# A change to a kernel

A Trainium2 kernel in raw Bass. Each change is traced through the code before it is run; then its result is given, and at the end why.

## The inputs

From the reference program:

~~~python
D_MODEL = 1024
BATCH = 1
SEQ = 256
DEPTH = 1
D_MIX = D_MODEL
D_POOL = D_MIX // 2
D_ATTN = D_MIX - D_POOL
POOL_WINDOWS = (2, 4, 8, 16)
N_POOL_GROUPS = len(POOL_WINDOWS)
POOL_GROUP_DIM = D_POOL // N_POOL_GROUPS
HEAD_DIM = 64
N_HEADS = D_ATTN // HEAD_DIM
DILATION_PAIRS = ((128, 1), (512, 4), (2048, 16))
Q_BLOCK = 128
D_PROJ_IN = D_POOL + 3 * D_ATTN
D_FF = 2816
N_MOD = 9
EPS = 1e-6
DEPTH_2 = 2
N_MIXERS = 2
N_HEADS_2 = D_MODEL // HEAD_DIM
MIX_WIDTH = N_HEADS_2 * HEAD_DIM
N_KV_A = max(1, N_HEADS_2 // 8)
N_KV_B = max(1, N_HEADS_2 // 4)
WINDOW = 128
MOBA_BLOCK = 256
MOBA_TOPK = 3
MOBA_Q_CHUNK = 16
ROPE_THETA = 10000.0
NORM_EPS = 1e-5
NEG = -1e30
N_LAYERS_A = (DEPTH_2 + 1) // 2
N_LAYERS_B = DEPTH_2 // 2
IN_A = 2 * MIX_WIDTH + 2 * N_KV_A * HEAD_DIM
IN_B = 2 * MIX_WIDTH + 2 * N_KV_B * HEAD_DIM
_drawn_inputs = setup_inputs
def setup_inputs(seed=0):
    out = dict(first_inputs(seed))
    for name, value in second_inputs(seed + 1).items():
        if name != "x":
            out[name + "_2"] = value
    return out
def setup_inputs(seed=0):
    import zlib
    import numpy as np
    out = dict(_drawn_inputs(seed))
    spreads = {}
    factors = {'b_ada': 2.69,
     'g_ffn1': 7.367,
     'g_mix': 4.872,
     'pool_scale': 5.284,
     'g_ffn2': 7.279,
     'norm_g_2': 8.0,
     'sinks_a_2': 5.317,
     'final_g_2': 2.943}
    for name, (base, spread) in spreads.items():
        noise = np.random.default_rng([zlib.crc32(name.encode()), seed]).standard_normal(out[name].shape)
        drawn = base * np.exp(spread * noise) if base else spread * noise
        out[name] = jnp.asarray(drawn.astype(out[name].dtype))
    for name, factor in factors.items():
        out[name] = (out[name] * factor).astype(out[name].dtype)
    return out
~~~

## The kernel

This version passes the check below. Parts that the changes do not touch are left out, as marked.

~~~python
from contextlib import ExitStack
import numpy as np
import concourse.bass as bass
from concourse import mybir
F32 = mybir.dt.float32
F32R = mybir.dt.float32r
ALU = mybir.AluOpType
ACT = mybir.ActivationFunctionType
AX_X = mybir.AxisListType.X
P = 128
S = 256
D = 1024
DC = D // P
F = 2816
UC = 256
UNIT = DC * UC
FB = F // UC
# ... lines 18 to 22 left out
MOD_UNITS = 9 * D // UC
MOD_START = 2 * D // UC
SW = 384
C_IDENT, C_ROT, C_DIST, C_MULT, C_WIN, C_CAUSAL = 0, 128, 256, 640, 1024, 1408
C_COS, C_SIN, C_COUNT, C_END = 1792, 2048, 2304, 2368
def shape_constants():
# ... lines 29 to 41 left out
    out[:, C_WIN:C_WIN + SW] = np.where((d >= 0) & (d < 128), 0.0, NEG)
    out[:, C_CAUSAL:C_CAUSAL + SW] = np.where(d >= 0, 0.0, NEG)
# ... lines 44 to 49 left out
        out[:, C_COUNT + 16 * g:C_COUNT + 16 * (g + 1)] = w / np.minimum(np.arange(16) + 1, w)
    return out
MIX_NORM = {"pool": 1, "window": 4, "causal": 5}
# ... lines 53 to 67 stand in the diff
            for i in range(1, 4):
                order += [f"Q{i}", f"TPV{i - 1}", "ROTQ", f"Z{i}", f"SC{i}"]
            order += ["OUTA", "TPV3", "OUTB", "OUT1", "OUT2", "OUT3"]
        for what in order:
# ... lines 72 to 74 left out
            if kind in ("U", "K", "V", "KV", "Q", "Z", "W"):
                st.update(job=True, p=p, first=p == first_job)
# ... lines 77 to 89 left out
            elif kind in ("ROTK", "ROTQ"):
                st.update(r=r, p=p - 1 if kind == "ROTQ" else first_job)
                r += 1
            elif kind == "SC":
                st.update(h=h, local=h - first_head, rots=r, mods=mods, q=q)
# ... lines 95 to 101 stand in the diff
                y += 2
            elif kind in ("OUTA", "OUTB", "OUT"):
                st["u"] = u
                st["first_y"] = first_y
                if kind != "OUTA":
# ... lines 107 to 110 left out
        for st, after in zip(steps, steps[1:]):
            st["next"] = after
        if name == "pool":
            u += 3 * FB
        plans[name] = steps
# ... lines 116 to 126 stand in the diff
    return sum(n not in BY_ROWS for n in range(MOD_START, a + 1))
def slot_before(a):
    return max([n for n in range(MOD_START, a) if ADA_SLOT[n] == ADA_SLOT[a]], default=-1)
START_ORDER = (4, 0, 5, 1, 6, 2, 7, 3)
FFN_UNIT = (0, 3 * FB + 12)
FFN_NORM = (0, 2)
RESIDUAL = {1: 0, 2: 1, 3: 2, 5: 3}
def build(nc, x, c, w_ada, b_ada, g_ffn1, w1_gate, w1_up, w1_down, g_mix, w_in, w_pool, pool_scale, w_out,
          g_ffn2, w2_gate, w2_up, w2_down, g_final, norm_g_2, w_in_a_2, sinks_a_2, w_in_b_2, w_out_2,
          final_g_2, shape_consts, out):
    with ExitStack() as ctx:
        def sb(name, shape, dt=F32):
            return ctx.enter_context(nc.sbuf_tensor(name, shape, dt))
        def sem(name):
            return ctx.enter_context(nc.semaphore(name))
# ... lines 142 to 144 left out
        ada = sb("ada", [P, 2, DC, UC])
        macc = sb("macc", [P, 2, UC])
# ... lines 147 to 156 left out
        hhi = sb("hhi", [P, 2, S], F32R)
        hlo = sb("hlo", [P, 2, S], F32R)
        kraw = sb("kraw", [P, 2, S])
# ... lines 160 to 168 stand in the diff
        yhi = sb("yhi", [P, DC, S], F32R)
        ylo = sb("ylo", [P, DC, S], F32R)
        consts = sb("consts", [P, C_END])
        ones = sb("ones", [P, P])
        wpool = sb("wpool", [P, 4, P])
        biasT = sb("biasT", [P, 72])
        gainT = sb("gainT", [P, 60])
        cpad = sb("cpad", [P, DC, 32])
        mod = sb("mod", [P, 72])
# ... lines 178 to 192 left out
        acc = [ctx.enter_context(nc.psum_tensor(f"acc{i}", [P, 512], F32)) for i in range(4)]
        sc = [ctx.enter_context(nc.psum_tensor(f"sc{i}", [P, 512], F32)) for i in range(2)]
        tp0 = ctx.enter_context(nc.psum_tensor("tp0", [P, 512], F32))
        stat = ctx.enter_context(nc.psum_tensor("stat", [P, 512], F32))
        tp = [tp0, acc[2]]
        rot_ps = sc[0]
# ... lines 199 to 205 stand in the diff
        rope_c, rope_s = tn[:, 0:2], tn[:, 2:4]
# ... lines 207 to 212 stand in the diff
        rotation = consts[:, C_ROT:C_ROT + P]
        cos2 = cos_r.unsqueeze(1).to_broadcast([P, 2, S])
# ... lines 215 to 220 left out
        start_slots = [raw[:, n, :].rearrange("p (c n) -> p c n", c=DC) for n in (1, 2)] + [ada[:, 0], ada[:, 1]]
        ada_at = [ada[:, 0], ada[:, 1], xo[:, :, :].rearrange("p b n -> p (b n)").rearrange("p (c n) -> p c n", c=DC)]
        c_mul = cpad[:, :, 0:1].to_broadcast([P, DC, UC])
# ... lines 224 to 226 left out
        ffn_used = sem("ffn_used")
# ... lines 228 to 234 left out
        row_done = sem("row_done")
# ... lines 236 to 242 left out
        macc_done = sem("macc_done")
        mod_cols = sem("mod_cols")
        mod_done = sem("mod_done")
# ... lines 246 to 322 left out
        def _(sp):
            def load_unit(u, view, add=0, reps=None):
                if u >= NS or reps is not None:
                    sp.wait_ge(lo_done, u - NS + 1 + (3 * reps if reps is not None else 0))
                sp.dma_start(raw[:, u % NS, :].rearrange("p (c n) -> p c n", c=view.shape[1]),
                             view).then_inc(landed[u % NS], 16)
            def load_ada(a, reps=None):
# ... lines 330 to 336 stand in the diff
                    sp.wait_ge(x_t, DC)
                sp.dma_start(ada_at[ADA_SLOT[a]], w_ada_v[:, :, bass.ds(col, UC)]).then_inc(ada_in[ADA_SLOT[a]], 16)
            sp.dma_start(xo[:, :, :], x[0].rearrange("(b p) n -> p b n", p=P)).then_inc(x_in, 16)
            sp.dma_start(consts[:, 0:P], shape_consts[:, 0:P]).then_inc(consts_in, 16)
            sp.dma_start(rowsB[52:60, :], c.rearrange("a (k p) -> (a k) p", p=P)).then_inc(rows_in, 16)
            sp.dma_start(rowsB[0:8, :], g_ffn1.rearrange("a (k p) -> (a k) p", p=P)).then_inc(rows_in, 16)
            sp.dma_start(rowsA, b_ada.rearrange("a (k p) -> (a k) p", p=P)).then_inc(rows_in, 16)
            for n, a in enumerate(START_ORDER):
                if n == 7:
                    load_unit(0, ffn_w[0][0][:, :, 0:UC])
                if n >= 4:
                    sp.wait_ge(row_done, n - 3)
                sp.dma_start(start_slots[n % 4], w_ada_v[:, :, a * UC:(a + 1) * UC]).then_inc(ada0_in[n % 4], 16)
            sp.wait_ge(row_done, 5)
            load_unit(1, ffn_w[0][1][:, :, 0:UC])
            for f in range(2):
                base = FFN_UNIT[f]
                gate, up, down = ffn_w[f]
# ... lines 355 to 360 left out
                if first:
                    sp.wait_ge(row_done, 6)
                    load_unit(2, gate[:, :, UC:2 * UC])
                    load_unit(3, up[:, :, UC:2 * UC])
                    sp.wait_ge(row_done, MOD_START)
                    load_ada(8)
                    load_ada(9)
                    load_unit(4, down[:, 0:2, :])
                for start, end in ((1, 4), (4, FB - 1)) if first else ((0, 4), (4, FB - 1)):
                    with sp.Fori(start, end) as j:
                        u = base + 2
                        load_unit(u, gate[:, :, bass.ds(j * UC + UC, UC)], reps=j)
                        load_unit(u + 1, up[:, :, bass.ds(j * UC + UC, UC)], reps=j)
                        load_unit(u + 2, down[:, bass.ds(j * 2, 2), :], reps=j)
                        if first:
# ... lines 376 to 391 stand in the diff
                            continue
                        n = st["i"] if st["kind"] != "OUTB" else 0
                        if st["kind"] in ("OUTB", "OUT"):
                            load_unit(st["u"], out_w[name][:, :, n * UC:(n + 1) * UC])
                        else:
                            at = first_col[name][st["kind"]] + n * UC
                            load_unit(st["u"], in_w[name][:, :, at:at + UC])
                        for a in ada_after.get(st["u"], ()):
                            load_ada(a)
                if first:
                    sp.dma_start(fgain[:, :], final_g_2.rearrange("(a n) -> a n", a=1).to_broadcast([P, D])
                                 ).then_inc(late_in, 16)
                    sp.dma_start(sinks[:, :], sinks_a_2.to_broadcast([P, 16])).then_inc(late_in, 16)
            for j in range(4):
                sp.wait_ge(res_out, j + 1)
                sp.dma_start(out[0].rearrange("(b p) n -> p b n", p=P)[:, :, j * UC:(j + 1) * UC],
                             xo[:, :, j * UC:(j + 1) * UC]).then_inc(out_sent, 16)
            sp.wait_ge(out_sent, 64)
        @block.gpsimd
        def _(pool):
            steps = [0]
            def link(ins):
                steps[0] += 1
                ins.then_inc(pool_step, 1)
                pool.wait_ge(pool_step, steps[0])
            def product(a, reps=None):
                to = ada[:, ADA_SLOT[a]]
                pool.wait_ge(ada_in[ADA_SLOT[a]], ada_landings(a) + (16 * reps if reps is not None else 0))
                nc.gpsimd.tensor_tensor(to, to, c_mul, ALU.mult).then_inc(prod_done, 1)
            def add_squares(k):
                for m in range(1, 4):
# ... lines 423 to 426 left out
                    nc.gpsimd.tensor_tensor(std[:, :], first, sq[:, m], ALU.add).then_inc(sqs_done, 1)
            nc.gpsimd.memset(ones[:, :], 1.0).then_inc(set_done, 1)
            nc.gpsimd.memset(pw[:, :, :], 0.0).then_inc(set_done, 1)
            nc.gpsimd.memset(cpad[:, :, :], 0.0).then_inc(set_done, 1)
# ... lines 431 to 437 stand in the diff
                    pool.wait_ge(sm_read, h - 1)
                slope = 2.0 ** (-8.0 * (h + 1) / 8)
                link(nc.gpsimd.tensor_scalar(alibi[:, h % 2], consts[:, C_DIST:C_DIST + SW], -slope, None, ALU.mult))
                nc.gpsimd.tensor_tensor(alibi[:, h % 2], alibi[:, h % 2], consts[:, C_MULT:C_MULT + SW],
                                        ALU.add).then_inc(alibi_done, 1)
            def pooling(g):
                src = tmp[:, g]
                own = tmp[:, g, 8:8 + S]
                for i in range(g + 1):
                    to = pw[:, i % 2]
                    link(nc.gpsimd.tensor_tensor(to[:, 8:8 + S], src[:, 8:8 + S], src[:, 8 - 2 ** i:8 - 2 ** i + S],
# ... lines 449 to 461 left out
            pool.wait_ge(hlo_done, FB)
# ... lines 463 to 483 left out
        def _(act):
            def high(u, reps=None, by=None):
# ... lines 486 to 488 left out
                act.wait_ge(landed[u % NS], n + 16 * reps if reps is not None else n)
# ... lines 490 to 523 left out
            def job(st):
# ... lines 525 to 533 left out
                elif kind == "K":
                    to = kd[:, 2 * i:2 * i + 2] if mixer == "pool" else kraw[:, :, :]
# ... lines 536 to 575 left out
            def duplicate(st):
                act.wait_ge(rope_done, st["r"] + 1)
                for half in range(2):
                    for src in range(2):
                        if st["mixer"] == "window":
                            to, of = kd[64 * half:64 * half + 64, src], kraw[64 * src:64 * src + 64, 0]
                        else:
                            to, of = kd[64 * half:64 * half + 64, src::2], kraw[64 * src:64 * src + 64, :]
# ... lines 584 to 601 left out
            def probabilities(st, n):
                h = st["h"] + n
                act.wait_ge(tp_done, h + 1)
                nc.scalar.activation(probT[:, h % 2], tp[h % 2][:, 0:SW], ACT.Copy).then_inc(pt_done, 1)
# ... lines 606 to 663 left out
            def ffn(f):
                base, n0 = FFN_UNIT[f], FB * f
                done = (FB * 3 - 1) * f
                def silu(i, reps=None):
                    add = reps if reps is not None else 0
                    if n0 + i > 0:
                        act.wait_ge(hid_done, n0 + i + add)
                    nc.scalar.activation(silu_g, sc[0][:, :].rearrange("p (b n) -> p b n", b=2),
                                         ACT.Silu).then_inc(silu_done, 1)
                def hidden_high(i, reps=None, buf=0):
                    act.wait_ge(hid_done, n0 + i + 1 + (reps if reps is not None else 0))
                    nc.scalar.activation(hid_hi[buf][:, :, :], hidden, ACT.Copy).then_inc(hhi_done, 1)
                act.wait_ge(ffn_used, done + 1)
                silu(0)
                high(base + 3)
                act.wait_ge(ffn_used, done + 2)
# ... lines 680 to 682 left out
                with act.Fori(0, FB - 2) as j:
                    act.wait_ge(ffn_used, 3 * j + (done + 3))
                    silu(1, reps=j)
                    high(u + 3, reps=j)
                    act.wait_ge(ffn_used, 3 * j + (done + 4))
                    high(u + 4, reps=j)
                    act.wait_ge(ffn_used, 3 * j + (done + 5))
# ... lines 690 to 692 left out
                act.wait_ge(ffn_used, 3 * n + done + 3)
                silu(n + 1)
                high(u + 3 * n + 3)
                act.wait_ge(ffn_used, 3 * n + done + 4)
                hidden_high(n + 1, buf=1)
                high(u + 3 * n + 4)
                act.wait_ge(ffn_used, 3 * n + done + 5)
# ... lines 700 to 707 left out
            for at, g in ((8, g_mix), (16, g_ffn2), (32, norm_g_2), (48, pool_scale)):
                rows = g.rearrange("a (k p) -> (a k) p", p=P)
                act.dma_start(rowsB[at:at + rows.shape[0], :], rows).then_inc(rows_in, 16)
# ... lines 711 to 752 left out
        def _(dve):
            steps = [0]
            def link(ins):
                steps[0] += 1
                ins.then_inc(dve_step, 1)
                dve.wait_ge(dve_step, steps[0])
            def low(u, reps=None):
                if u >= UNITS:
                    return
                dve.wait_ge(hi_done, u + 1 + (3 * reps if reps is not None else 0))
                nc.vector.tensor_tensor(wlo[:, u % NS], raw[:, u % NS], whi[:, u % NS].bitcast(F32),
                                        ALU.subtract).then_inc(lo_done, 1)
            def residual(k, chunks=range(DC)):
                for m in chunks:
                    dve.wait_ge(delta, DC * RESIDUAL[k] + 2 * (m // 2) + 2)
                    bank = acc[m // 2] if k in (1, 3) else out_acc[RESIDUAL[k]][m // 2]
                    upd = bank[:, (m % 2) * S:(m % 2 + 1) * S]
                    if k == 5:
                        ins = nc.vector.tensor_tensor(hT[:, m], upd, hT[:, m], ALU.add)
                    else:
                        gate = mod[:, 40 + m:41 + m] if k == 2 else gate_h[:, k // 2, m:m + 1]
                        ins = nc.vector.scalar_tensor_tensor(out=hT[:, m], in0=upd, scalar=gate, in1=hT[:, m],
                                                             op0=ALU.mult, op1=ALU.add)
                    ins.then_inc(res_done, 1)
            def inverse_deviation(k):
                dve.wait_ge(std_done, k + 1)
# ... lines 779 to 784 stand in the diff
                            dve.wait_ge(nlo_done, DC * tnum[k] + m - 3)
                        nc.vector.scalar_tensor_tensor(out=tn[:, m % 4], in0=hT[:, m], scalar=norm_gain(k, m),
                                                       in1=rstd[:, :], op0=ALU.mult, op1=ALU.mult).then_inc(t_done, 1)
                    if m > 0:
                        n = m - 1
                        dve.wait_ge(nhi_done, DC * tnum[k] + n + 1)
                        nc.vector.scalar_tensor_tensor(out=nlo[:, n], in0=tn[:, n % 4], scalar=norm_shift(k, n),
                                                       in1=nhi[:, n].bitcast(F32), op0=ALU.add,
# ... lines 793 to 807 left out
            def plain_inverse():
                dve.wait_ge(plain_std, 1)
                link(nc.vector.reciprocal(rstd3, std[:, :]))
# ... lines 811 to 813 left out
                                                   in1=rstd3, op0=ALU.mult, op1=ALU.mult).then_inc(res_done, 1)
            def reduce_products(a, reps=None):
# ... lines 816 to 833 stand in the diff
                    out=coefA[:, k, lo:up], in0=mod[:, 24 * k + 8 + lo:24 * k + 8 + up], scalar=1.0,
                    in1=gainT[:, gain_col[k] + lo:gain_col[k] + up], op0=ALU.add, op1=ALU.mult)
            def copy_row(n):
                dve.wait_ge(row_done, n + 1)
                if n >= 2:
# ... lines 839 to 845 stand in the diff
                dve.wait_ge(mod_cols, 2 * i + 2)
                both = slice(2 * i, 2 * i + 2)
                nc.vector.tensor_tensor(mod[:, 0:16].rearrange("p (k n) -> p k n", k=2)[:, :, both],
                                        pair_ps[i][:, 0:4].rearrange("p (k n) -> p k n", k=2),
                                        biasT[:, 0:16].rearrange("p (k n) -> p k n", k=2)[:, :, both],
                                        ALU.add).then_inc(mod_done, 2)
                dve.wait_ge(mod_done, 2 * i + 2)
                link(coefficient(0, 2 * i, 2 * i + 2))
# ... lines 854 to 874 left out
            def rope(st):
# ... lines 876 to 879 left out
                if one:
                    src, ps = kraw[:, 0], rot_ps[:, 0:S]
                    a, b, to, co, si = rope_c[:, 0], rope_s[:, 0], kraw[:, 0], cos_r, sin_r
                else:
                    src = kraw[:, :, :] if st["kind"] == "ROTK" else qraw[:, :, :]
                    ps = rot_ps[:, :].rearrange("p (b n) -> p b n", b=2)
                    a, b, co, si = rope_c, rope_s, cos2, sin2
                    to = kraw[:, :, :] if st["kind"] == "ROTK" else qT[:, :, :]
# ... lines 888 to 891 left out
                nc.vector.tensor_tensor(to, a, b, ALU.add).then_inc(rope_done, 1)
            def masked_max(st, n):
# ... lines 894 to 899 left out
                else:
                    at = C_WIN if st["mixer"] == "window" else C_CAUSAL
# ... lines 902 to 941 left out
            def mixer(name):
                before, query = None, None
                for st in PLANS[name]:
# ... lines 945 to 983 left out
                    elif kind in ("OUTB", "OUT"):
# ... lines 985 to 989 left out
                        if st["i"] < 3 or name == "causal":
                            low(st["u"] + NS)
# ... lines 992 to 998 stand in the diff
                pair = acc[st["p"] % 2][:, :].rearrange("p (b n) -> p b n", b=2)
                nc.vector.tensor_tensor(pair, pair, rstd2, ALU.mult).then_inc(zr_done, 1)
            def gate(st):
                dve.wait_ge(job_out, st["p"] + 1)
                pair = acc[st["p"] % 2][:, :].rearrange("p (b n) -> p b n", b=2)
                nc.vector.scalar_tensor_tensor(out=sz[:, :, :], in0=sz[:, :, :], scalar=1.0, in1=pair, op0=ALU.add,
                                               op1=ALU.mult).then_inc(z_done, 1)
            def ffn(f):
                base, n0 = FFN_UNIT[f], FB * f
                done = (FB * 3 - 1) * f
                up_ps = sc[1][:, :].rearrange("p (b n) -> p b n", b=2)
                def hidden_product(i, reps=None):
                    add = reps if reps is not None else 0
                    dve.wait_ge(silu_done, n0 + i + 1 + add)
                    if n0 + i > 0:
                        dve.wait_ge(hlo_done, n0 + i + add)
                    nc.vector.tensor_tensor(hidden, silu_g, up_ps, ALU.mult).then_inc(hid_done, 1)
                def hidden_low(i, reps=None, buf=0):
                    dve.wait_ge(hhi_done, n0 + i + 1 + (reps if reps is not None else 0))
                    nc.vector.tensor_tensor(hid_lo[buf][:, :, :], hidden, hid_hi[buf][:, :, :].bitcast(F32),
                                            ALU.subtract).then_inc(hlo_done, 1)
                low(base + 3)
                dve.wait_ge(ffn_used, done + 2)
                hidden_product(0)
                low(base + 4)
                hidden_low(0)
# ... lines 1025 to 1031 stand in the diff
                        low(u + 3, reps=j)
                        dve.wait_ge(ffn_used, 3 * j + (done + 4))
                        hidden_product(1, reps=j)
                        low(u + 4, reps=j)
# ... lines 1036 to 1048 stand in the diff
                u = base + 2 + 3 * n
                low(u + 3)
                dve.wait_ge(ffn_used, 3 * n + done + 4)
                hidden_product(n + 1)
                hidden_low(n + 1, buf=1)
# ... lines 1054 to 1067 stand in the diff
                else:
                    for m in range(DC):
                        residual(3, (m,))
                        if m:
                            input_low(4, m - 1)
# ... lines 1073 to 1084 stand in the diff
            nc.vector.memset(tiny[:, 3:4], EPS1 * EPS2).then_inc(set_done, 1)
            dve.wait_ge(rows_t, 2)
            nc.vector.tensor_copy(biasT[:, :], sc[0][:, 0:72]).then_inc(gains_done, 1)
            nc.vector.tensor_copy(gainT[:, :], sc[0][:, 128:188]).then_inc(gains_done, 1)
            dve.wait_ge(c_done, 1)
            for m in range(DC):
                dve.wait_ge(x_t, 2 * (m // 2) + 2)
                nc.vector.tensor_copy(hT[:, m], acc[m // 2][:, (m % 2) * S:(m % 2 + 1) * S]).then_inc(res_done, 1)
# ... lines 1093 to 1103 left out
                pair_out(i)
                normalise_pair(i)
            low(1)
# ... lines 1107 to 1113 stand in the diff
            dve.wait_ge(mod_done, 32)
            link(coefficient(2))
            normalise(2)
            low(FFN_UNIT[1] + 2)
            ffn(1)
            low(FFN_UNIT[1] + 3 * FB + 2)
# ... lines 1120 to 1125 left out
            nc.vector.tensor_reduce(fst[:, 0], fss[:, :, :], AX_X, ALU.add).then_inc(fsum_done, 1)
# ... lines 1127 to 1135 left out
        def _(pe):
            mm = nc.tensor.matmul
# ... lines 1138 to 1141 left out
            def sum_squares(k, m, first, last=False):
                if m is None:
                    pe.wait_ge(sqs_done, 3 * k)
                else:
                    pe.wait_ge(sq_done, DC * k + m + 1)
                src = std[:, :] if m is None else sq[:, m % 4]
                mm(ss_ps, ones[:, :], src, start=first, stop=last).then_inc(ss_done, 1)
            def sums_within(k, n):
                if n == 6:
                    sum_squares(k, None, True)
                elif n == 7:
                    sum_squares(k, 4, False)
                    sum_squares(k, 5, False)
# ... lines 1155 to 1166 stand in the diff
                if n >= 2:
                    pe.wait_ge(macc_done, n - 1)
                for ch in range(DC):
                    part = slice(32 * (ch % 4), 32 * (ch % 4) + 32)
                    ins = mm(row_ps[n % 2][part, 0:UC], cpad[:, ch, :], start_slots[n % 4][:, ch, :], start=ch < 4,
                             stop=ch >= 4, skip_group_check=True)
                ins.then_inc(row_done, 1)
            def late_rows(a):
                pe.wait_ge(ada_in[ADA_SLOT[a]], ada_landings(a))
                pe.wait_ge(macc_done, a)
                for ch in range(DC):
                    part = slice(32 * (ch % 4), 32 * (ch % 4) + 32)
                    ins = mm(late_row_ps[part, 0:UC], cpad[:, ch, :], ada_at[ADA_SLOT[a]][:, ch, :], start=ch < 4,
                             stop=ch >= 4, skip_group_check=True)
                ins.then_inc(row_done, 1)
            def pair_sums(i):
                for at, n in ((2, 2 * i), (0, 2 * i + 1)):
                    pe.wait_ge(macc_done, n + 1)
# ... lines 1185 to 1187 left out
                    ins.then_inc(mod_cols, 1)
            def project(bank, slot, k=None, chunks=(0, 1), over=range(DC)):
                hi, lo = rows8(whi, slot), rows8(wlo, slot)
                order = [(m, ch) for m in chunks for ch in range(DC)]
                if k is not None:
                    order = [(m, ch) for ch in over for m in chunks]
                for m, ch in order:
                    if k is not None and m == 0:
                        pe.wait_ge(nlo_done, DC * tnum[k] + ch + 1)
                    at = slice(m * P, (m + 1) * P)
# ... lines 1198 to 1200 left out
            def project_rows(bank, slot, col, width, at0):
                hi, lo = rows8(whi, slot), rows8(wlo, slot)
                for b in range(2):
                    for ch in range(DC):
                        tok = slice(b * P, (b + 1) * P)
                        to = bank[:, at0 + b * width:at0 + (b + 1) * width]
# ... lines 1207 to 1212 left out
            def job(st):
# ... lines 1214 to 1238 left out
                if kind == "V":
                    ins = project_rows(bank, u % NS, 0, UC, 0)
# ... lines 1241 to 1245 left out
                    token_columns(MIX_NORM[st["mixer"]])
                    ins = project(bank, u % NS, chunks=(1,))
# ... lines 1248 to 1255 stand in the diff
                elif kind == "Z":
                    if st["mixer"] == "window" and st["i"] == 0:
                        pe.wait_ge(plain_sums, 1)
                        pe.wait_ge(rcol_done, 1)
                        mm(ss_ps, ones[:, :], plain_sq[0], start=True, stop=True).then_inc(plain_mm, 1)
# ... lines 1261 to 1274 left out
            def rotate(st):
# ... lines 1276 to 1280 left out
                if st["kind"] == "ROTK" and st["mixer"] == "window":
                    mm(rot_ps[:, 0:S], rotation, kraw[:, 0], start=True, stop=True).then_inc(rot_done, 1)
# ... lines 1283 to 1286 left out
            def scores(st, heads):
                if st["mixer"] == "pool":
                    pe.wait_ge(job_out, st["q"] + 1)
                    pe.wait_ge(mod_done, st["mods"])
# ... lines 1291 to 1310 left out
            def values(st, pair):
# ... lines 1312 to 1317 left out
                to = o_ps[pair]
                cols = [head_place(st["mixer"], st["local"] + 2 * pair + n)[2] for n in range(2)]
# ... lines 1320 to 1339 left out
            def out_product(st, j, m, chunks, first, last):
                hi, lo = rows8(whi, st["u"] % NS), rows8(wlo, st["u"] % NS)
                at = slice(m * P, (m + 1) * P)
                for ch in chunks:
                    if j == 0 and m == 0:
                        y_ready(st, ch)
                    to = out_acc[RESIDUAL[MIX_NORM[st["mixer"]] + 1]][j]
# ... lines 1347 to 1349 left out
            def out_rows(st, j, b, chunks, last):
                hi, lo = rows8(whi, st["u"] % NS), rows8(wlo, st["u"] % NS)
                tok = slice(b * P, (b + 1) * P)
                to = out_acc["last"][j][:, b * S:(b + 1) * S]
# ... lines 1354 to 1361 left out
            def residual_rows(j):
                for b in range(2):
                    for n in range(2):
                        at = b * S + n * P
                        mm(out_acc["last"][j][:, at:at + P], hT[:, 2 * j + n, b * P:(b + 1) * P], ident,
                           start=(b == 0 and n == 0), stop=False, skip_group_check=True)
            def out_step(st, before):
# ... lines 1369 to 1371 left out
                early, late = range(0, 6), range(6, 8)
                if kind in ("OUTA", "OUT"):
                    pe.wait_ge(lo_done, st["u"] + 1)
                    pe.wait_ge(job_out, st["jobs"] - (kind == "OUTA"))
# ... lines 1376 to 1402 left out
                if kind == "OUTB":
                    out_product(st, 0, 0, late, False, True).then_inc(delta, 1)
                    out_product(st, 0, 1, late, False, True).then_inc(delta, 1)
# ... lines 1406 to 1412 left out
            def mixer(name):
                before = None
                for st in PLANS[name]:
# ... lines 1416 to 1421 left out
                    elif kind == "SC":
                        if st["next"]["kind"] == "OUTA" and name == "pool":
# ... lines 1424 to 1428 left out
                    elif kind in ("OUTA", "OUTB", "OUT"):
                        out_step(st, before)
                    elif kind == "ROW":
                        late_rows(st["i"])
# ... lines 1433 to 1438 stand in the diff
                        mod_sum(st["i"], ps[:, 0:2])
                        mod_sum(st["i"] + 1, ps[:, 2:4])
                    before = st
            def ffn(f):
                base, n0, k = FFN_UNIT[f], FB * f, FFN_NORM[f]
                def gate(u, i, reps=None, norm=None):
                    add = reps if reps is not None else 0
                    pe.wait_ge(lo_done, u + 1 + 3 * add)
                    if n0 + i > 0:
                        pe.wait_ge(silu_done, n0 + i + add)
                    if norm == 0:
                        project(sc[0], u % NS, norm, over=range(0, 2))
                        pair_sums(3)
                    project(sc[0], u % NS, norm, over=range(2 if norm == 0 else 0, DC)).then_inc(ffn_used, 1)
                def up(u, i, reps=None):
                    add = reps if reps is not None else 0
                    pe.wait_ge(lo_done, u + 1 + 3 * add)
                    if n0 + i > 0:
                        pe.wait_ge(hid_done, n0 + i + add)
                    project(sc[1], u % NS).then_inc(ffn_used, 1)
                def down(u, i, reps=None, buf=0):
                    add = reps if reps is not None else 0
                    hi, lo = rows2(whi, u % NS), rows2(wlo, u % NS)
                    first = reps is None and i == 0
                    pe.wait_ge(lo_done, u + 1 + 3 * add)
                    pe.wait_ge(hlo_done, n0 + i + 1 + add)
                    for m in range(DC):
                        for n in range(2):
                            at = slice(m * P, (m + 1) * P)
                            ins = split_product(acc[m // 2][:, (m % 2) * S:(m % 2 + 1) * S], hi[:, n, at], lo[:, n, at],
                                                hid_hi[buf][:, n], hid_lo[buf][:, n],
                                                first and m % 2 == 0 and n == 0, False)
                        yield m, ins
                gate(base, 0, norm=k)
# ... lines 1473 to 1518 stand in the diff
            nc.tensor.transpose(sc[0][:, 128:188], rowsB, ident[0:60, 0:60]).then_inc(rows_t, 1)
            pe.wait_ge(x_in, 16)
            for m in range(DC):
                for b in range(2):
                    at = (m % 2) * S + b * P
                    ins = nc.tensor.transpose(acc[m // 2][:, at:at + P], xo[:, b, m * P:(m + 1) * P], ident)
# ... lines 1525 to 1529 left out
            for m in range(DC):
                sum_squares(0, m, m == 0, m == DC - 1)
# ... lines 1532 to 1534 left out
                ada_rows(2 * i + 1)
                if i < 3:
                    pair_sums(i)
# ... lines 1538 to 1544 stand in the diff
tnum = {0: 0, 1: 1, 2: 2, 4: 3, 5: 4}
z_pairs = {"window": 4, "causal": 12}
def y_chunk(st, n):
# ... lines 1548 to 1551 left out
        for st in PLANS[name]:
# ... lines 1553 to 1575 left out
~~~

## The check

Each version is built for the chip and then run in the instruction-level simulator with its race detector on. The run must end, and the outputs must be finite and agree with the reference within bounds. A version can fail by a data race, a semaphore race, a deadlock, NaN or inf, wrong values, a read of memory that it has not written, or a refusal by the build. The simulator fills memory that was never written with NaN and refuses most reads of bytes that still belong to an earlier tile.

## Change 1, to the kernel above

~~~diff
--- before.py
+++ after.py
@@ -53,15 +53,16 @@
 STAT = {4: 3, 5: 4}
 def mixer_plan():
     u, p, r, h, g, y, z = 3 * FB, 0, 0, 0, 0, 0, 0
-    mods = MOD_START
+    mods = 20
     plans = {}
     for name in ("pool", "window", "causal"):
         steps = []
         first_job, first_head, first_pair, first_y, first_rot = p, h, g, y, r
         if name == "pool":
-            order = ["U0", "ROW23", "U1", "MOD22", "ROW24", "K0", "ROW25", "K1", "MOD24", "ROW26", "V0", "ROW27", "Q0",
-                     "MOD26", "ROW28", "W0", "W1", "V1", "SC0", "Q1", "TPV0", "SC1", "OUTA", "TPV1", "OUTB", "ROW29",
-                     "OUT1", "MOD28", "ROW30", "OUT2", "ROW31", "OUT3", "MOD30"]
+            order = ["U0", "ROW20", "U1", "ROW21", "K0", "MOD20", "ROW22", "K1", "ROW23", "V0", "MOD22", "ROW24",
+                     "Q0", "ROW25", "W0", "MOD24", "ROW26", "W1", "ROW27", "V1", "SC0", "Q1", "TPV0", "SC1", "OUTA",
+                     "TPV1", "OUTB", "MOD26", "ROW28", "OUT1", "ROW29", "OUT2", "MOD28", "ROW30", "OUT3", "ROW31",
+                     "MOD30"]
         else:
             order = ["KV0", "Q0"] if name == "window" else ["K0", "V0", "Q0"]
             order += ["ROTK", "ROTQ", "Z0", "SC0"]
@@ -95,7 +96,6 @@
                 h += 4
             elif kind == "MOD":
                 st["h"] = h
-                mods = 22
             elif kind == "TPV":
                 st.update(h=first_head + 4 * i, g=g, y=y, local=4 * i)
                 g += 2
@@ -116,11 +116,11 @@
     assert u == 3 * FB + 12 + 3 * FB + 13 + 14
     return plans, u
 PLANS, UNITS = mixer_plan()
-BY_ROWS = range(20, 32)
-ADA_SLOT = {a: 1 if 9 <= a < 20 else a % 2 for a in range(MOD_START, MOD_UNITS)}
-ADA_SLOT.update({a: (0, 2, 1)[(a - 20) % 3] for a in BY_ROWS})
+BY_ROWS = range(19, 32)
+ADA_SLOT = {a: 1 if 9 <= a < 19 else a % 2 for a in range(MOD_START, MOD_UNITS)}
+ADA_SLOT.update({a: (0, 2, 1)[(a - 19) % 3] for a in BY_ROWS})
 def macc_slot(a):
-    return a % 2 if a in BY_ROWS else ADA_SLOT[a]
+    return a - 10 if 10 <= a < 19 else a - 34 if a >= 34 else None
 def ada_landings(a):
     return 16 * sum(ADA_SLOT[n] == ADA_SLOT[a] for n in range(MOD_START, a + 1))
 def products(a):
@@ -160,9 +160,8 @@
         kd = sb("kd", [P, 4, S])
         qraw = sb("qraw", [P, 2, S])
         qT = sb("qT", [P, 2, S])
-        vv = sb("vv", [P, 2, 512])
+        vp = sb("vp", [P, 10, UC])
         sz = sb("sz", [P, 2, S])
-        prob = sb("prob", [P, 4, SW])
         probT = sb("probT", [P, 2, SW])
         alibi = sb("alibi", [P, 2, SW])
         og = sb("og", [P, 2, S])
@@ -199,7 +198,7 @@
         out_acc = {1: [acc[0], acc[1]] * 2, 3: [acc[1], acc[0]] * 2, "last": [acc[1], acc[0], acc[2], acc[3]]}
         o_ps = [acc[3], stat]
         ss_ps = stat[:, 0:S]
-        mod1_ps, mod2_ps, mod3_ps = stat[:, S:S + 4], sc[0][:, 0:4], acc[3][:, 0:4]
+        mod1_ps, mod2_ps, mod3_ps = stat[:, S:S + 16], sc[0][:, 0:8], acc[3][:, 0:4]
         row_ps = acc[0:2]
         late_row_ps = tp0
         pair_ps = [tp0, acc[2], acc[3], sc[1]]
@@ -207,6 +206,9 @@
         cos_r, sin_r, rstd3 = sq[:, 0], sq[:, 1], sq[:, 2]
         rcol_ps = stat[:, S + 8:S + 10]
         plain_sq = [tmp[:, m, 0:S] for m in range(4)] + [pw[:, m, 0:S] for m in range(2)] + [og[:, m] for m in range(2)]
+        vv = vp[:, 0:4, :].rearrange("p (b k) n -> p b (k n)", b=2)
+        prob = vp[:, 4:10, :].rearrange("p k n -> p (k n)").rearrange("p (s n) -> p s n", s=4)
+        sums_at = vp[:, :, :].rearrange("p k n -> p (k n)")
         rowsA = kd[0:72, 0, 0:P]
         rowsB = kd[0:60, 1, 0:P]
         ident = consts[:, C_IDENT:C_IDENT + P]
@@ -330,7 +332,7 @@
                 col = a * UC if reps is None else reps * UC + a * UC
                 last = slot_before(a)
                 if last in BY_ROWS:
-                    sp.wait_ge(row_done, MOD_START + last - 20 + 1)
+                    sp.wait_ge(row_done, MOD_START + last - 19 + 1)
                 elif last >= 0:
                     sp.wait_ge(macc_done, last + 1 + (reps if reps is not None else 0))
                 elif ADA_SLOT[a] == 2:
@@ -376,16 +378,17 @@
                             load_ada(10, reps=j - 1)
                     if end == 4 and first:
                         sp.dma_start(consts[:, P:C_END], shape_consts[:, P:C_END]).then_inc(tables_in, 16)
+                        load_ada(19)
                         load_ada(20)
-                        load_ada(21)
                     elif end == 4:
                         load_ada(34)
                         load_ada(35)
                 load_unit(base + 32, down[:, 2 * (FB - 1):2 * FB, :])
                 if first:
                     sp.dma_start(wpool[:, :, :], w_pool[0].rearrange("g c d -> c g d")).then_inc(wpool_in, 16)
-                    ada_after = {3 * FB: (19,), 3 * FB + 2: (22,), 3 * FB + 3: (23,), 3 * FB + 4: (24, 25), 3 * FB + 5: (26,),
-                                 3 * FB + 6: (27,), 3 * FB + 7: (28,), 3 * FB + 10: (29,), 3 * FB + 11: (30, 31)}
+                    ada_after = {3 * FB: (21,), 3 * FB + 2: (22,), 3 * FB + 3: (23,), 3 * FB + 4: (24,), 3 * FB + 5: (25,),
+                                 3 * FB + 6: (26,), 3 * FB + 7: (27,), 3 * FB + 8: (28,), 3 * FB + 9: (29,),
+                                 3 * FB + 10: (30,), 3 * FB + 11: (31,)}
                 for name in ("pool",) if first else ("window", "causal"):
                     for st in PLANS[name]:
                         if "u" not in st or st["kind"] == "OUTA":
@@ -431,7 +434,7 @@
             pool.wait_ge(c_done, 1)
             product(8)
             product(9)
-            with pool.Fori(0, FB - 1) as j:
+            with pool.Fori(0, FB - 2) as j:
                 product(10, reps=j)
             def bias(h):
                 if h >= 2:
@@ -779,6 +782,10 @@
                 link(nc.vector.reciprocal(rstd[:, :], std[:, :]))
             def normalise(k):
                 inverse_deviation(k)
+                if k == 1:
+                    mod_out(16, mod2_ps, 4)
+                    dve.wait_ge(mod_done, 20)
+                    link(coefficient(1))
                 for m in range(DC + 1):
                     if m < DC:
                         if m >= 4:
@@ -816,18 +823,17 @@
                 add = reps if reps is not None else 0
                 dve.wait_ge(prod_done, products(a) + add)
                 slot = macc_slot(a)
-                last = max([n for n in range(a) if (n % 2 if n < MOD_START else macc_slot(n)) == slot], default=-1)
-                if last >= 0:
-                    dve.wait_ge(mod_cols, last + 1 + add)
-                nc.vector.tensor_reduce(macc[:, slot], ada[:, slot].rearrange("p c n -> p n c"), AX_X,
+                if slot is None:
+                    dve.wait_ge(mod_cols, a - 1)
+                    to = macc[:, a % 2]
+                else:
+                    to = sums_at[:, slot * UC:(slot + 1) * UC] if reps is None else sums_at[:, bass.ds(reps * UC + slot * UC, UC)]
+                nc.vector.tensor_reduce(to, ada[:, ADA_SLOT[a]].rearrange("p c n -> p n c"), AX_X,
                                         ALU.add).then_inc(macc_done, 1)
-            def mod_out(a, count=2, reps=None):
-                n = 2 * count
-                dve.wait_ge(mod_cols, a + count + (reps if reps is not None else 0))
-                late = reps is None and 19 <= a
-                ps = (mod3_ps if late and 22 <= a < 30 else mod2_ps if late and a < 32 else mod1_ps)[:, 0:n]
-                at = 2 * a if reps is None else reps * 2 + 2 * a
-                nc.vector.tensor_tensor(mod[:, bass.ds(at, n)], ps, biasT[:, bass.ds(at, n)],
+            def mod_out(a, ps, count=2):
+                dve.wait_ge(mod_cols, a + count)
+                cols = slice(2 * a, 2 * (a + count))
+                nc.vector.tensor_tensor(mod[:, cols], ps[:, 0:2 * count], biasT[:, cols],
                                         ALU.add).then_inc(mod_done, count)
             def coefficient(k, lo=0, up=8):
                 return nc.vector.scalar_tensor_tensor(
@@ -839,7 +845,7 @@
                     dve.wait_ge(mod_cols, n - 1)
                 nc.vector.tensor_copy(macc[:, n % 2], row_ps[n % 2][:, 0:UC]).then_inc(macc_done, 1)
             def copy_late_row(a):
-                dve.wait_ge(row_done, MOD_START + a - 20 + 1)
+                dve.wait_ge(row_done, MOD_START + a - 19 + 1)
                 dve.wait_ge(mod_cols, a - 1)
                 nc.vector.tensor_copy(macc[:, a % 2], late_row_ps[:, 0:UC]).then_inc(macc_done, 1)
             def pair_out(i):
@@ -992,7 +998,7 @@
                     elif kind == "ROW":
                         copy_late_row(st["i"])
                     elif kind == "MOD":
-                        mod_out(st["i"])
+                        mod_out(st["i"], mod2_ps if st["i"] == 30 else mod3_ps)
                     before = st
             def scale_z(st):
                 dve.wait_ge(job_done, st["p"] + 1)
@@ -1025,7 +1031,6 @@
                 if f == 0:
                     reduce_products(8)
                     reduce_products(9)
-                    mod_out(8, 1)
                 for start, end in ((0, FB - 2),) if f == 0 else ((0, 2), (2, 6), (6, FB - 2)):
                     with dve.Fori(start, end) as j:
                         u = base + 2
@@ -1036,13 +1041,11 @@
                         hidden_low(1, reps=j)
                         low(u + 5, reps=j)
                         if f == 0:
-                            mod_out(9, 1, reps=j)
                             reduce_products(10, reps=j)
                     if end == 2:
                         reduce_products(32)
                         reduce_products(33)
                     elif end == 6:
-                        mod_out(32)
                         reduce_products(34)
                         reduce_products(35)
                 n = FB - 2
@@ -1054,14 +1057,13 @@
                 low(u + 4)
                 if f == 0:
                     low(u + 5)
-                    mod_out(9 + n, 1)
-                    reduce_products(10 + n)
                 if f == 1:
-                    mod_out(34)
+                    mod_out(32, mod1_ps, 4)
                     dve.wait_ge(mod_done, MOD_UNITS)
                     link(nc.vector.tensor_scalar(gate_h[:, 1], mod[:, 64:72], 0.5, None, ALU.mult))
                 else:
-                    dve.wait_ge(mod_done, 19)
+                    mod_out(8, mod1_ps, 8)
+                    dve.wait_ge(mod_done, 16)
                     link(nc.vector.tensor_scalar(gate_h[:, 0], mod[:, 16:24], 0.5, None, ALU.mult))
                 if f == 0:
                     residual(1)
@@ -1073,12 +1075,7 @@
                     input_low(4, DC - 1)
                     low(u + 5)
                 if f == 0:
-                    copy_late_row(20)
-                    copy_late_row(21)
-                    mod_out(19, 1)
-                    dve.wait_ge(mod_done, 20)
-                    link(coefficient(1))
-                    mod_out(20)
+                    copy_late_row(19)
             nc.vector.memset(tiny[:, 0:1], EPS1)
             nc.vector.memset(tiny[:, 1:2], EPS2)
             nc.vector.memset(tiny[:, 2:3], 0.0)
@@ -1107,7 +1104,6 @@
             low(2)
             ffn(0)
             normalise(1)
-            copy_late_row(22)
             low(FFN_UNIT[0] + 3 * FB + 2)
             dve.wait_ge(tables_in, 16)
             mixer("pool")
@@ -1155,12 +1151,12 @@
             def sums_after(k):
                 sum_squares(k, 6, False)
                 sum_squares(k, 7, False, True)
-            def mod_sum(a, to, reps=None):
-                pe.wait_ge(macc_done, a + 1 + (reps if reps is not None else 0))
+            def mod_sum(a, to):
+                pe.wait_ge(macc_done, a + 1)
                 slot = macc_slot(a)
+                sums = macc[:, a % 2] if slot is None else vp[:, slot]
                 for n in range(2):
-                    ins = mm(to[:, n:n + 1], macc[:, slot, n * P:(n + 1) * P], ones[:, 0:1],
-                             start=True, stop=True)
+                    ins = mm(to[:, n:n + 1], sums[:, n * P:(n + 1) * P], ones[:, 0:1], start=True, stop=True)
                 ins.then_inc(mod_cols, 1)
             def ada_rows(n):
                 pe.wait_ge(ada0_in[n % 4], 16 * (n // 4 + 1))
@@ -1248,8 +1244,8 @@
                 elif kind == "Q" and st["next"]["kind"] == "TPV":
                     project(bank, u % NS, chunks=(0,))
                     if st["mixer"] == "pool":
-                        pe.wait_ge(macc_done, 29)
-                        pe.wait_ge(mod_done, 28)
+                        pe.wait_ge(macc_done, 28)
+                        pe.wait_ge(mod_done, 26)
                     transposes(st["next"], 0)
                     transposes(st["next"], 1)
                     ins = project(bank, u % NS, chunks=(1,))
@@ -1433,6 +1429,7 @@
                     elif kind == "MOD":
                         ps = mod3_ps
                         if st["i"] == 30:
+                            sums_after(2)
                             pe.wait_ge(sm_read, st["h"])
                             ps = mod2_ps
                         pe.wait_ge(mod_done, st["i"])
@@ -1473,46 +1470,29 @@
                 up(base + 1, 0)
                 gate(base + 2, 1)
                 up(base + 3, 1)
-                if f == 0:
-                    mod_sum(8, mod1_ps[:, 0:2])
                 for m, ins in down(base + 4, 0):
                     if m == DC - 1:
                         ins.then_inc(ffn_used, 1)
-                if f == 0:
-                    pe.wait_ge(mod_done, 9)
-                    mod_sum(9, mod1_ps[:, 0:2])
-                for start, end in ((1, FB - 1),) if f == 0 else ((1, 3), (3, FB - 1)):
-                    with pe.Fori(start, end) as j:
-                        gate(base + 2, 1, reps=j)
-                        up(base + 3, 1, reps=j)
-                        for m, ins in down(base + 4, 0, reps=j):
-                            if m == DC - 1:
-                                ins.then_inc(ffn_used, 1)
-                        if f == 0:
-                            pe.wait_ge(mod_done, 9 + j)
-                            mod_sum(9, mod1_ps[:, 0:2], reps=j)
-                    if end == 3:
-                        mod_sum(32, mod1_ps[:, 0:2])
-                        mod_sum(33, mod1_ps[:, 2:4])
-                if f == 1:
-                    pe.wait_ge(mod_done, 34)
-                    mod_sum(34, mod1_ps[:, 0:2])
-                    mod_sum(35, mod1_ps[:, 2:4])
+                with pe.Fori(1, FB - 1) as j:
+                    gate(base + 2, 1, reps=j)
+                    up(base + 3, 1, reps=j)
+                    for m, ins in down(base + 4, 0, reps=j):
+                        if m == DC - 1:
+                            ins.then_inc(ffn_used, 1)
+                first_unit, count = (8, 8) if f == 0 else (32, 4)
+                for n in range(count):
+                    mod_sum(first_unit + n, mod1_ps[:, 2 * n:2 * n + 2])
                 for m, ins in down(base + 32, FB - 1, buf=1):
                     ins.then_inc(delta, 1)
-                    if f == 0 and m == 5:
-                        mod_sum(19, mod2_ps[:, 0:2])
-                    if f == 0:
-                        sums_within(1, m)
                 if f == 0:
-                    late_rows(20)
-                    late_rows(21)
-                if f == 0:
+                    pe.wait_ge(mod_done, 16)
+                    sum_squares(1, None, True)
+                    sum_squares(1, 4, False)
+                    sum_squares(1, 5, False)
+                    late_rows(19)
                     sums_after(1)
-                    pe.wait_ge(mod_done, 20)
-                    mod_sum(20, mod2_ps[:, 0:2])
-                    mod_sum(21, mod2_ps[:, 2:4])
-                    late_rows(22)
+                    for n in range(4):
+                        mod_sum(16 + n, mod2_ps[:, 2 * n:2 * n + 2])
             pe.wait_ge(consts_in, 16)
             pe.wait_ge(rows_in, 128)
             nc.tensor.transpose(sc[0][:, 0:72], rowsA, ident[0:72, 0:72]).then_inc(rows_t, 1)
@@ -1538,7 +1518,6 @@
             ffn(0)
             pe.wait_ge(tables_in, 16)
             mixer("pool")
-            sums_after(2)
             ffn(1)
             mixer("window")
             mixer("causal")
~~~

### Trace

1. Hunks, in order.
 - Plan: `mods = 20`; the pool order now has ROW20..ROW31 and MOD20..MOD30.
 - `BY_ROWS` becomes 19..31, with new `ADA_SLOT`. `macc_slot` gives 0..8 for units 10..18, 0 and 1 for 34 and 35, else None.
 - `vv` and `prob` become views of `vp`; `sums_at` is a third view.
 - `mod1_ps` grows to 16 columns of `stat`, `mod2_ps` to 8 columns of `sc[0]`.
 - SP: row offset 19, loads of 19 and 20 in ffn 0, new `ada_after`.
 - Pool: product loop one trip shorter.
 - DVE: reductions go to `vp`; `mod_out` takes its bank; units 16..19 leave in `normalise(1)`.
 - PE: modulation sums are batched after the loops; waits become 28 and 26; `sums_after(2)` moves into MOD30.

2. Sizes of `vp` [P,10,256]. `vv` takes 4*256 = 1024 = 2*512 elements; `prob` takes 6*256 = 1536 = 4*384. Storage is unchanged and all three views merge contiguous dims. Highest sum slot: unit 18 at slot 8, columns 2048..2303 of 2560, in bounds.

3. Unit counts. MOD_START is 8 and FB is 11. Pool's `Fori(0, FB - 2)` gives 10..18, SP's `load_ada(10, reps=j - 1)` for j=1..9 gives 10..18, and DVE's `reduce_products(10, reps=j)` for j=0..8 gives 10..18. All use `ada[:, 1]`. `products(10)` is 3, so the last wait is `prod_done` 11, equal to the units 8..18. `ada_landings(10)` is 32; trip 8 waits for 160, the tenth landing of slot 1. `load_ada` waits `macc_done` 10+reps, so unit 18 waits for 18, the reduction of 17.

4. Can a reduction overwrite a live sum? Units 8 and 9 use `macc[:, a % 2]` and wait `mod_cols` 7 and 8. Pair sums raise it by two each, reaching 8 at `pair_sums(3)`. Units 10..18 have distinct `vp` slots, so no wait is needed among them. Row 19 goes to `macc[:, 1]` after `mod_cols >= 18`, later than `mod_sum(9)`, which read the old contents.

5. End of ffn 0. PE runs `mod_sum(8)`..`mod_sum(15)` into `stat` columns 256..271; the last needs `macc_done` 16, produced at DVE trip j=5. The PE loop is already complete, so DVE was not starved. DVE waits `mod_cols` 16, copies 16 columns and raises `mod_done` from 8 to 16.
 Does the next sum of squares collide with that read, since `ss_ps` is in the same bank? The Trainium skill's PSUM page makes simultaneous engine accesses to one bank and quadrant an error. `pe.wait_ge(mod_done, 16)` stands immediately before `sum_squares(1, None, True)`; the collision is excluded.
 Its start flag clears written-bits of `stat` only after the mod columns are consumed. The squares group then runs None, 4, 5, 6, 7 with only `tp0` written in between, so it is not broken.

6. Is there a cycle around unit 19? DVE finishes `residual(1)`, then `copy_late_row(19)` waits `row_done` 9 and `mod_cols` 18. PE issues `late_rows(19)` (needs `macc_done` 19 and `ada_in[0]` 32), `sums_after(1)`, then mod sums 16, 17 and 18, all from `vp`. That reaches 19 columns without the copy. `mod_sum(19)` waits `macc_done` 20, which the copy supplies. DVE then reaches `mod_out(16, mod2_ps, 4)`, waiting 20. No cycle.
 Bank `sc[0]`: the last down waits `hlo_done` 11, which follows the last silu read. Later PE work on norm 1 waits `nlo_done`, after DVE's read. Coefficient 1 needs mod columns 32..39, units 16..19: present. Shift columns 24..31 come from units 12..15, and gate columns 16..23 from 8..11, complete at `mod_done` 16.

7. Pool plan, PE and DVE counters. ROW a waits `macc_done >= a`. The copy of a waits `mod_cols >= a-1`:
 - copies 20 and 21 need 19 and 20, have 20;
 - 22 and 23 need 21 and 22 after MOD20 gives 22;
 - 24 and 25 need 23 and 24 after MOD22 gives 24;
 - 26 and 27 after MOD24 gives 26;
 - 28 and 29 after MOD26 gives 28;
 - 30 and 31 after MOD28 gives 30.
 Every MOD follows both of its rows, and DVE and PE walk the same list.

8. Banks in the mixer. TPV0 transposes use `tp0`; the waits `macc_done` 28 and `mod_done` 26 match ROW27 and MOD24, the last late users of `tp0` and `acc[3]` before it. After OUTB, MOD26 writes `acc[3]`, which is `o_ps[0]`; OUTB multiplies chunks 6 and 7 behind `y_ready`, whose body is left out. The earlier order also put a late row and MOD28 behind OUTB. SC0 waits `mod_done` 20, enough because MOD20..MOD28 no longer use `sc[0]`; only 16..19 did. MOD30 uses `sc[0]` after `sm_read`.

9. SP order against ROWs. Units are U0=33, U1=34, K0=35, K1=36, V0=37, Q0=38, V1=39, Q1=40, OUT 41..44. Slots cycle 0,2,1 from 19, so a waits for ROW a-3: after 35, 22 waits row_done 9; after 36, 23 waits ROW20; after 38, 25 waits ROW22 (after K0); after 40, 27 waits ROW24 (after V0); after 44, 31 waits ROW28. The last blocks unit 45. With three raw slots (inferred from the low calls), DVE wants 45 at OUT1, and ROW28 stands before OUT1. Unit 38 is wanted at K0, behind ROW21, which is what 24 waits for. No printed cycle.
 `load_ada(21)` waits `macc_done` 19, the reduction of 18, before DVE's `low(34)`. Loads 19 and 20: slot 0 waits `macc_done` 9, and slot 2 waits the x transposes.

10. Handoff to ffn 1. Unit 32 reuses slot 0 after 31: `row_done` 21, equal to 8+13. ROW31 now follows OUT3, so a load of 32 placed ahead of unit 46 would stall DVE at OUT2. SP's opening lines for ffn 1 are left out, so that order cannot be decided and is not counted as a fault.

11. `sums_after(2)` before MOD30 waits for squares 6 and 7 of residual 2. DVE's OUT3 step precedes its MOD30 step, and DVE goes from `mixer("pool")` straight to the `mod_done` 32 wait, so the residual lies inside the mixer. `stat` is untouched between.

12. ffn 1. Reductions 32 and 33 wait `mod_cols` 31 and 32, reached in MOD30. Units 34 and 35 write `vp` slots 0 and 1, old `vv`; PE's pool reads of it precede the `ffn_used` increments DVE has waited on. PE sums 32..35 need `macc_done` 36, supplied without any wait on these sums. `mod_out(32, mod1_ps, 4)` waits 36 and raises `mod_done` 32 to 36. Residual 3 comes after, so later `stat` writes for norm 4 are behind that read. `rcol_ps`, columns 8..9 of that area, is also later.

13. Could another name alias `vp` during ffn 0? The definitions of `silu_g` and `hidden` are left out; the other printed aliases use `tmp`, `pw`, `og`, `kd`, `sq`, `raw` and others, none of them `vp`. No printed access to `vv` or `prob` falls inside the ffn.

14. Weighing. Every printed count meets its wait. The riskiest new access is PE's restart of `stat` beside DVE's 16-column read, closed by `pe.wait_ge(mod_done, 16)`. The residual risk is the unseen SP order at unit 32 and unseen aliases. The forecast is a pass.

Verdict before the run: it passes the check (chance of passing: 80 in 100).

### Result

The version passed the check. It also gave the right result on a Trainium2 chip.

## Why change 1 passed

A near version deadlocked:

~~~text
DeadlockException: Deadlock detected!
simulate(): machine quiescent with 22 timeline(s) still parked — deadlock:
  core 0 I-1636: parked on SemWait { wait: SyncWait { sync_type: semaphore, id: 167, ant_name: Some("pv_done"), wait_mode: sem_ge_imm, wait_value: Some(1), wait_reg: None }, receive_overhead_ns: 11 }
  core 0 I-220: parked on SemWait { wait: SyncWait { sync_type: semaphore, id: 116, ant_name: Some("row_done"), wait_mode: sem_ge_imm, wait_value: Some(18), wait_reg: None }, receive_overhead_ns: 0 }
[cut]
~~~

From that version to this one:

~~~diff
--- before.py
+++ after.py
@@ -62,6 +62,6 @@
             order = ["U0", "ROW20", "U1", "ROW21", "K0", "MOD20", "ROW22", "K1", "ROW23", "V0", "MOD22", "ROW24",
                      "Q0", "ROW25", "W0", "MOD24", "ROW26", "W1", "ROW27", "V1", "SC0", "Q1", "TPV0", "SC1", "OUTA",
-                     "TPV1", "OUTB", "MOD26", "ROW28", "ROW29",
-                     "OUT1", "MOD28", "ROW30", "OUT2", "ROW31", "OUT3", "MOD30"]
+                     "TPV1", "OUTB", "MOD26", "ROW28", "OUT1", "ROW29", "OUT2", "MOD28", "ROW30", "OUT3", "ROW31",
+                     "MOD30"]
         else:
             order = ["KV0", "Q0"] if name == "window" else ["K0", "V0", "Q0"]
@@ -1245,6 +1245,6 @@
                     project(bank, u % NS, chunks=(0,))
                     if st["mixer"] == "pool":
-                        pe.wait_ge(macc_done, 29)
-                        pe.wait_ge(mod_done, 28)
+                        pe.wait_ge(macc_done, 28)
+                        pe.wait_ge(mod_done, 26)
                     transposes(st["next"], 0)
                     transposes(st["next"], 1)
@@ -1430,4 +1430,5 @@
                         ps = mod3_ps
                         if st["i"] == 30:
+                            sums_after(2)
                             pe.wait_ge(sm_read, st["h"])
                             ps = mod2_ps
@@ -1518,5 +1519,4 @@
             pe.wait_ge(tables_in, 16)
             mixer("pool")
-            sums_after(2)
             ffn(1)
             mixer("window")
~~~

The weakest place is the PE step for Q1. Its next step is TPV0, so between the two halves of the projection PE stops at `pe.wait_ge(macc_done, 28)` and `pe.wait_ge(mod_done, 26)`. By then the pool order has issued rows up to ROW27 and sums up to MOD24. Copying row 27 brings `macc_done` to 28, and MOD24 covers units 24 and 25, so `mod_done` is 26. Both waits are met exactly.

The near version asked for 29 and 28 there. Those values come from DVE's copy of row 28 and from MOD26, and PE issues its ROW28 and MOD26 steps only after Q1. PE would be waiting on work behind itself in its own queue. The message fits: `row_done` stands at 17 after ROW27 (8 start rows plus rows 19 to 27), and I-220 waits for 18, which is row 28. That waiter is likely the load of unit 31; the copy of row 28 asks for 18 too, but DVE reaches it only after its SC1 and OUTB steps. I-1636 waits for the first `pv_done`, which likely lies beyond the blocked transposes.

In the original kernel 29 and 28 were right, because ROW28 and MOD26 stood before Q1. Both versions place ROW28 after OUTB, so the changed order around OUT1 does not explain the stall.

The deciding rule comes from the code: an in-order queue cannot wait for a count that its own later instructions must cause.

The trace in hindsight. The forecast was right. 

Step 8 decided it: "the waits `macc_done` 28 and `mod_done` 26 match ROW27 and MOD24" is the very pair that the near version had wrong. Step 7's row and sum counts support it.

Step 9 rested on an inferred count of three raw slots, step 10 on SP's left-out opening of ffn 1, step 13 on left-out definitions, and step 8 partly on the left-out body of `y_ready`. The pass settles the doubt about the load of unit 32 stalling, and shows no detected clash on `vp`.

To carry over. When steps of an in-order engine plan are moved, recount every hard-coded semaphore wait in the steps they cross against the increments whose causes that engine has already issued.
